# A change to a kernel

A Trainium2 kernel in Tile. Each change is traced through the code before it is run; then its result is given, and at the end why.

## The inputs

From the reference program:

~~~python
D_MODEL = 1024
BATCH = 1
SEQ = 256
DEPTH = 2
HEAD_DIM = 64
N_HEADS = D_MODEL // HEAD_DIM
N_MIXERS = 4
GROUP_HEADS = N_HEADS // N_MIXERS
GROUP_WIDTH = GROUP_HEADS * HEAD_DIM
D_FF = 4 * D_MODEL
NORM_EPS = 1e-6
Q_BLOCK = 128
NEG_INF = -1e30
FORCE = 1e30
TINY = 1e-30
N_BUCKETS = 32
MAX_DISTANCE = 128
N_BIAS_HEADS = 3 * GROUP_HEADS
MOBA_BLOCK = 256
MOBA_TOPK = 3
MOBA_Q_CHUNK = 64
NSA_KV_DIM = HEAD_DIM
CMP_LEN = 32
CMP_STRIDE = 16
CMP_HIDDEN = 256
SLC_LEN = 64
SLC_TOPN = 4
WINDOW = 512
DIFF_HALF = HEAD_DIM // 2
SPLIT_SIZES = ((GROUP_WIDTH,) * 3
               + (GROUP_WIDTH,) * 3
               + (GROUP_WIDTH,)
               + (NSA_KV_DIM,) * 6
               + (3 * GROUP_HEADS,)
               + (GROUP_WIDTH,) * 3)
D_IN = sum(SPLIT_SIZES)
kernel_name = "hybrid_sb_moba_nsa_diff_block"
_drawn_inputs = setup_inputs
def setup_inputs(seed: int = 0) -> dict:
    key = jax.random.key(seed)
    ks = jax.random.split(key, 17)
    f32 = jnp.float32
    def nrm(k, shape, scale):
        return jax.random.normal(k, shape, f32) * scale
    return {
        "x": nrm(ks[0], (BATCH, SEQ, D_MODEL), 1.0),
        "w_in": nrm(ks[1], (DEPTH, D_MODEL, D_IN), D_MODEL ** -0.5),
        "w_out": nrm(ks[2], (DEPTH, D_MODEL, D_MODEL), D_MODEL ** -0.5),
        "w_up": nrm(ks[3], (DEPTH, D_MODEL, D_FF), D_MODEL ** -0.5),
        "w_down": nrm(ks[4], (DEPTH, D_FF, D_MODEL), D_FF ** -0.5),
        "norm_attn": 1.0 + nrm(ks[5], (DEPTH, D_MODEL), 0.05),
        "norm_mlp": 1.0 + nrm(ks[6], (DEPTH, D_MODEL), 0.05),
        "cmp_pos_k": nrm(ks[7], (DEPTH, CMP_LEN, HEAD_DIM), 0.1),
        "cmp_pos_v": nrm(ks[8], (DEPTH, CMP_LEN, HEAD_DIM), 0.1),
        "cmp_k_w1": nrm(ks[9], (DEPTH, CMP_LEN * HEAD_DIM, CMP_HIDDEN), (CMP_LEN * HEAD_DIM) ** -0.5),
        "cmp_k_w2": nrm(ks[10], (DEPTH, CMP_HIDDEN, HEAD_DIM), CMP_HIDDEN ** -0.5),
        "cmp_v_w1": nrm(ks[11], (DEPTH, CMP_LEN * HEAD_DIM, CMP_HIDDEN), (CMP_LEN * HEAD_DIM) ** -0.5),
        "cmp_v_w2": nrm(ks[12], (DEPTH, CMP_HIDDEN, HEAD_DIM), CMP_HIDDEN ** -0.5),
        "diff_lambda": nrm(ks[13], (DEPTH, 4, DIFF_HALF), 0.1),
        "diff_subln": 1.0 + nrm(ks[14], (DEPTH, HEAD_DIM), 0.05),
        "rel_bias": nrm(ks[15], (N_BUCKETS, N_BIAS_HEADS), 0.2),
        "final_norm": 1.0 + nrm(ks[16], (D_MODEL,), 0.05),
    }
def setup_inputs(seed=0):
    import zlib
    import numpy as np
    out = dict(_drawn_inputs(seed))
    spreads = {}
    factors = {'cmp_pos_k': 27.529, 'cmp_pos_v': 3.232, 'diff_lambda': 11.904}
    for name, (base, spread) in spreads.items():
        noise = np.random.default_rng([zlib.crc32(name.encode()), seed]).standard_normal(out[name].shape)
        drawn = base * np.exp(spread * noise) if base else spread * noise
        out[name] = jnp.asarray(drawn.astype(out[name].dtype))
    for name, factor in factors.items():
        out[name] = (out[name] * factor).astype(out[name].dtype)
    return out
~~~

## The kernel

This version passes the check below. Parts that the changes do not touch are left out, as marked.

~~~python
# ... lines 1 to 4 stand in the diff
import concourse.tile as tile
from concourse import mybir
from concourse._compat import with_exitstack
F32 = mybir.dt.float32
F32R = mybir.dt.float32r
AF = mybir.ActivationFunctionType
ALU = mybir.AluOpType
PSUM = bass.MemoryType.PSUM
DEPTH = 2
D = 1024
# ... lines 15 to 20 stand in the diff
GROUPS = (("vg", 396), ("nqk", 512), ("sqk", 512), ("dqk", 512), ("v2", 512), ("mqk", 512))
GOFF = {}
_o = 0
for _n, _w in GROUPS:
    GOFF[_n] = _o
    _o += 8 * _w
def _columns():
    start = np.cumsum([0] + [256] * 7 + [64] * 6 + [12] + [256] * 3)
    names = ("sbq sbk sbv mbq mbk mbv nsq kc vc ks vs kw vw g dfq dfk dfv").split()
    col = {n: np.arange(start[i], start[i + 1]) for i, n in enumerate(names)}
    cat = lambda *a: np.concatenate([col[n] for n in a])
    return {"nqk": cat("nsq", "ks", "kw", "kc", "vc"), "vg": cat("sbv", "vs", "vw", "g"),
            "sqk": cat("sbq", "sbk"), "dqk": cat("dfq", "dfk"), "v2": cat("dfv", "mbv"),
            "mqk": cat("mbq", "mbk")}
C_ID, C_TRI, C_BD, C_MSB, C_S, C_VAL, C_ONE = 0, 128, 256, 384, 640, 656, 658
C_N = 659
def _constants():
# ... lines 38 to 52 left out
    large = 16 + (np.log(nf / np.float32(16)) / np.float32(math.log(8.0)) * np.float32(16)).astype(np.int32)
    bucket = np.where(n < 16, n, np.minimum(large, 31))
    hot = np.zeros((32, 512), np.float32)
    hot[bucket, np.arange(512)] = 1.0
    rows = np.zeros((12, 513), np.float32)
    rows[:, :512] = np.where(dist < 0, NEG, 0.0)[None, :]
    rows[:8, 512] = 8.0
    rows[8:, 512] = math.sqrt(32.0)
    return c, hot, rows
@with_exitstack
def trunk(ctx: ExitStack, tc: tile.TileContext, x, w_in, w_out, w_up, w_down, gains, pos, cw1, cw2,
          lamv, subln, table, fnorm, cst, hot, rows, out, dbg=None):
    nc = tc.nc
    R = lambda ap: ap.bitcast(F32R)
    F = lambda ap: ap.bitcast(F32)
    cp = ctx.enter_context(tc.tile_pool(name="consts", bufs=1))
    wp = ctx.enter_context(tc.tile_pool(name="weights", bufs=1))
    ap = ctx.enter_context(tc.tile_pool(name="acts", bufs=1))
    pp = ctx.enter_context(tc.tile_pool(name="psum", bufs=1, space=PSUM))
    def ps_acc():
        return pp.tile([128, 512], F32, name="acc", tag="acc", bufs=4)
    def ps_att():
        return pp.tile([128, 512], F32, name="att", tag="att", bufs=3)
    def ps_av():
        return pp.tile([128, 512], F32, name="av", tag="av", bufs=1)
    def t2(dt=F32):
        return ap.tile([128, 512], dt, name="t2", tag="t2", bufs=10)
    def small(n, dt=F32):
        return ap.tile([128, n], dt, name=f"sm{n}", tag=f"sm{n}", bufs=8)
    def mm(o, a, b, start, stop):
        nc.tensor.matmul(o, a, b, start=start, stop=stop, skip_group_check=True)
    cnt = [0]
    def evac(o, i):
        cnt[0] += 1
        if cnt[0] % 2:
            nc.scalar.activation(o, i, AF.Copy)
        else:
            nc.vector.tensor_copy(o, i)
    def split(hi, lo, src):
        nc.scalar.activation(hi, src, AF.Copy)
        nc.vector.tensor_sub(lo, src, F(hi))
# ... lines 94 to 98 left out
    c = cp.tile([128, C_N], F32, name="cst")
# ... lines 100 to 102 left out
    ident = c[:, C_ID:C_ID + 128]
    idr = cp.tile([128, 128], F32R, name="idr")
    nc.vector.tensor_copy(idr, ident)
    msb = cp.tile([128, 256], F32R, name="msb")
    nc.vector.tensor_copy(msb, c[:, C_MSB:C_MSB + 256])
    negone = cp.tile([128, 128], F32, name="negone")
# ... lines 109 to 111 left out
    onecol = c[:, C_ONE:C_ONE + 1]
    Bt = cp.tile([128, 12, 256], F32, name="Bt")
    Bc = cp.tile([128, 2, 4, 16], F32, name="Bc")
    lam = cp.tile([128, DEPTH], F32, name="lam")
    gsub = cp.tile([128, DEPTH], F32, name="gsub")
    def setup_bias():
        tb = ap.tile([32, 12], F32, name="tb")
        nc.scalar.dma_start(tb, table)
        ht = t2()
        nc.scalar.dma_start(ht[:32], hot)
        rt = ap.tile([12, 513], F32, name="rt", tag="rt")
        nc.scalar.dma_start(rt, rows)
        p = ps_att()
        mm(p[:12], tb, ht[:32], True, True)
        vb = t2()
        nc.vector.scalar_tensor_tensor(vb[:12], p[:12], rt[:, 512:513], rt[:, :512], op0=ALU.mult, op1=ALU.add)
        scr = nc.dram_tensor("bias_scratch", (12, 512), F32).ap()
        nc.scalar.dma_start(scr, vb[:12])
        for g in range(6):
            hk = t2()
            nc.scalar.dma_start(hk.rearrange("p (h j) -> p h j", h=2),
                                bass.AP(tensor=scr.tensor, offset=scr.offset + 2 * g * 512,
                                        ap=[[1, 128], [512, 2], [1, 256]]))
            hs = hk.rearrange("p (h j) -> p h j", h=2)
            rev = bass.AP(tensor=hs.tensor, offset=hs.offset + 255, ap=[hs.ap[0], hs.ap[1], [-1, 256]])
            nc.vector.tensor_copy(Bt[:, 2 * g:2 * g + 2, :], rev)
        nc.vector.memset(Bc, 8.0 * NEG)
        nc.vector.tensor_copy(Bc[:, 1, :, 0:15], Bt[:, 4:8, 31:256:16])
        nc.vector.tensor_copy(Bc[:, 0, :, 0:7], Bt[:, 4:8, 159:256:16])
    def setup_small():
# ... lines 142 to 145 left out
        for l in range(DEPTH):
            for i in range(2):
                b = l * 128 + i * 64
                nc.vector.scalar_tensor_tensor(scr[:, :32], lv[:, b:b + 32], 1.0, lv[:, b + 32:b + 64],
                                               op0=ALU.mult, op1=ALU.mult, accum_out=d[:, 2 * l + i:2 * l + i + 1])
        e = small(4)
        nc.scalar.activation(e, d, AF.Exp)
        for l in range(DEPTH):
            li = 0.8 - 0.6 * math.exp(-0.3 * l)
            nc.vector.scalar_tensor_tensor(lam[:, l:l + 1], e[:, 2 * l:2 * l + 1], li,
                                           e[:, 2 * l + 1:2 * l + 2], op0=ALU.add, op1=ALU.subtract)
        sl = small(2)
        nc.scalar.dma_start(sl, subln)
# ... lines 159 to 173 stand in the diff
        for t in range(2):
            for k4 in range(2):
                p = ps_att()
                for kk in range(4):
                    k = 4 * k4 + kk
                    nc.tensor.transpose(p[:, kk * 128:(kk + 1) * 128], src[t][:, k * 128:(k + 1) * 128], ident)
                for kk in range(4):
                    k = 4 * k4 + kk
                    g = gn[:, gi, k:k + 1]
                    pk = p[:, kk * 128:(kk + 1) * 128]
                    h, lo = xh[:, k, t * 128:(t + 1) * 128], xl[:, k, t * 128:(t + 1) * 128]
# ... lines 185 to 194 left out
    def make_rstd(t):
        ms = meansq(t)
        r = small(1)
        nc.gpsimd.tensor_tensor(r, ms, half, op=ALU.pow)
        return r
    def normed():
        res = []
        for t in range(2):
            r = make_rstd(t)
            xn = ap.tile([128, D], F32, name="xn", tag="xn", bufs=2)
# ... lines 205 to 241 stand in the diff
        lo = ap.tile([128, 2, 256], F32R, name="qtl", tag="qt", bufs=14)
        hf, lf = (a.rearrange("p a b -> p (a b)") for a in (h, lo))
        if scale is None:
            split(hf, lf, p)
        else:
            nc.scalar.activation(hf, p, AF.Copy, scale=scale)
            nc.vector.scalar_tensor_tensor(lf, p, scale, F(hf), op0=ALU.mult, op1=ALU.subtract)
        return h, lo
    def mm3(o, a, b, start=True, stop=True):
        mm(o, a[0], b[0], start, False)
        mm(o, a[0], b[1], False, False)
        mm(o, a[1], b[0], False, stop)
    def view(pr, f):
        return f(pr[0]), f(pr[1])
    def soft_scores(p, P, bias, scale, nm, sm):
        nc.vector.tensor_tensor_reduce(out=P, in0=p, in1=bias, scale=-scale, scalar=3e38,
                                       op0=ALU.add, op1=ALU.min, accum_out=nm)
        nc.scalar.activation(P, P, AF.Exp, bias=nm, scale=-1.0, accum_out=sm)
    def pt_blocks(P):
        p = ps_att()
        nc.tensor.transpose(p[:, 0:128], P[:, 256:384], ident)
        nc.tensor.transpose(p[:, 128:256], P[:, 0:128], ident)
        nc.tensor.transpose(p[:, 256:384], P[:, 128:256], ident)
        o = t2()
        evac(o[:, :384], p[:, :384])
        return o
    def av(oT, hh, PT, v0, v1, start, stop):
        o = oT[64 * hh:64 * hh + 64]
        mm(o[:, 0:256], v0, PT[:, 0:256], start, False)
        mm(o[:, 128:256], v1, PT[:, 256:384], False, stop)
    def to_mix(src):
        h = ap.tile([128, 256], F32R, name="mixh", tag="mix", bufs=16)
        lo = ap.tile([128, 256], F32R, name="mixl", tag="mix", bufs=16)
# ... lines 275 to 289 stand in the diff
        nc.vector.reciprocal(r, r)
        return r
    def head(pr, h, w=64):
# ... lines 293 to 341 stand in the diff
            nc.scalar.activation(y, v, AF.Ln)
            nc.scalar.activation(y, y, AF.Exp, scale=-0.5)
            w = t2()
            nc.vector.tensor_mul(w[:, :256], y, y)
            nc.vector.scalar_tensor_tensor(w[:, :256], w[:, :256], -0.5, v, op0=ALU.mult, op1=ALU.mult)
            nc.vector.scalar_tensor_tensor(y, w[:, :256], 1.5, y, op0=ALU.add, op1=ALU.mult)
# ... lines 348 to 385 stand in the diff
        pst = ap.tile([128, 2, 16], F32, name="pst", tag="pst", bufs=2)
        nc.scalar.dma_start(pst, pos[l])
        for kv in range(2):
            xm = ap.tile([128, 16, 2, 16], F32R, name="xm", tag="xm", bufs=2)
            for b in range(2):
                ps = pc[64 * kv:64 * kv + 64, b:b + 1]
                src = bass.AP(tensor=ps.tensor, offset=ps.offset, ap=[ps.ap[0], [2, 16], [16, 15]])
                xf = XF[64 * b:64 * b + 64, kv, :, 0:15]
                evac(xf, src)
            nc.vector.tensor_copy(XF[:, kv, :, 15], pst[:, kv])
            split(xm[:, :, 0, :], xm[:, :, 1, :], XF[:, kv])
# ... lines 397 to 411 stand in the diff
            for hc in range(2):
                mm(p[:, hc * 16:hc * 16 + 16], o[:32, hc * 128:(hc + 1) * 128], c[:32, C_S:C_S + 16], True, True)
            evac(Hd[:, kv * 32:(kv + 1) * 32], p[:, :32])
        H = Hd[:, :64].rearrange("p (a b) -> p a b", b=16)
        G = ap.tile([128, 4, 4, 32], F32, name="G", tag="G", bufs=1)
        nc.vector.memset(G, 0.0)
        Xh, U = t2(), t2()
        v3 = lambda a: a[:, :60].rearrange("p (a b) -> p a b", b=15)
        nc.vector.tensor_add(v3(Xh), H[:, :, 0:15], H[:, :, 15:16].to_broadcast([128, 4, 15]))
# ... lines 421 to 431 left out
        w2 = ap.tile([128, 2, 2, 64], F32, name="w2", tag="w2", bufs=2)
# ... lines 433 to 439 left out
        for i in range(2):
            r = slice(64 * i, 64 * i + 64)
            split(KC[0][r, i], KC[1][r, i], p[r, 0:16])
        p = ps_att()
        for hc in range(2):
            mm(p[:, 0:64], G[:, 2 + hc].rearrange("p a b -> p (a b)"), w2[:, 1, hc], hc == 0, hc == 1)
        VC = ap.tile([128, 64], F32, name="VC", tag="VC", bufs=2)
        evac(VC, p[:, 0:64])
        return VC
    Pc = cp.tile([128, 2, 4, 32], F32, name="Pc")
    nc.vector.memset(Pc, 0.0)
# ... lines 451 to 457 stand in the diff
            r, o = slice(64 * b, 64 * b + 64), slice(64 - 64 * b, 128 - 64 * b)
# ... lines 459 to 521 stand in the diff
        Vn = ap.tile([128, 2, 128], F32, name="Vn", tag="Vn", bufs=1)
        gates = ap.tile([128, 2, 12], F32, name="gates", tag="gates", bufs=2)
        for t in range(2):
            nc.scalar.activation(Vs[:, t], acc[t][:, 0:256], AF.Copy)
            nc.vector.tensor_copy(Vn[:, t], acc[t][:, 256:384])
# ... lines 527 to 563 stand in the diff
    def mlp(l):
        xh, xl = make_xT(2 * l + 1, [xs[:, t] for t in range(2)])
        r2 = [small(1), small(1)]
        for t in range(2):
            nc.vector.reciprocal(r2[t], meansq(t))
# ... lines 569 to 575 stand in the diff
                    mm(o, hi[:, ks], xh[:, k], c2 == 0 and k == 0, False)
                    mm(o, hi[:, ks], xl[:, k], False, False)
                    mm(o, lo[:, ks], xh[:, k], False, k == 7)
            r, s = t2(), t2()
# ... lines 580 to 599 stand in the diff
            down(j, h)
            h = nxt
        for t in range(2):
            for f in range(2):
                sl = xs[:, t, f * 512:(f + 1) * 512]
                nc.vector.scalar_tensor_tensor(sl, acc[t][f], r2[t], sl, op0=ALU.mult, op1=ALU.add)
    for l in range(DEPTH):
        mix = attention(l, make_xT(2 * l, normed()))
        out_proj(l, mix)
        mlp(l)
    fn = wp.tile([128, 2048], F32, name="wraw", tag="wraw", bufs=3)
    nc.sync.dma_start(fn[:, :D], fnorm.to_broadcast([128, D]))
    ov = out.rearrange("b (t p) d -> p (b t) d", p=128)
    for t in range(2):
        o = wp.tile([128, 2048], F32, name="wraw", tag="wraw", bufs=3)
        nc.vector.scalar_tensor_tensor(o[:, :D], xs[:, t], make_rstd(t), fn[:, :D], op0=ALU.mult, op1=ALU.mult)
        nc.sync.dma_start(ov[:, t], o[:, :D])
def layout(inputs):
    a = {k: np.asarray(v) for k, v in inputs.items()}
    col = _columns()
    w = a["w_in"].reshape(DEPTH, 8, 128, D_IN).transpose(0, 2, 1, 3)
    w_in = np.concatenate([w[..., col[n]].reshape(DEPTH, 128, -1) for n, _ in GROUPS], axis=2)
    w_up = a["w_up"].reshape(DEPTH, 8, 128, 16, 2, 128).transpose(0, 3, 2, 4, 1, 5).reshape(DEPTH, 16, 128, 2048)
    w_down = a["w_down"].reshape(DEPTH, 16, 2, 128, D).transpose(0, 1, 3, 2, 4).reshape(DEPTH, 16, 128, 2048)
    w_out = a["w_out"].reshape(DEPTH, 4, 2, 128, D).transpose(0, 1, 3, 2, 4).reshape(DEPTH, 4, 128, 2048)
    cols = lambda g: g.reshape(DEPTH, 8, 128).transpose(2, 0, 1)
    gains = np.stack([cols(a["norm_attn"]), cols(a["norm_mlp"])], axis=2).reshape(128, 2 * DEPTH, 8)
    pos = np.stack([a[f"cmp_pos_{n}"].reshape(DEPTH, 16, 128).transpose(0, 2, 1) for n in "kv"], axis=2)
    cw1 = np.stack([a[f"cmp_{n}_w1"].reshape(DEPTH, 16, 128, 256).transpose(0, 2, 1, 3).reshape(DEPTH, 128, 4096)
                    for n in "kv"], axis=1)
    cw2 = np.stack([a[f"cmp_{n}_w2"].reshape(DEPTH, 2, 128, 64).transpose(0, 2, 1, 3) for n in "kv"], axis=2)
    subln = np.concatenate([a["diff_subln"]] * 2, axis=1).T
    cst, hot, rows = _constants()
# ... lines 633 to 636 left out
def kernel(**inputs):
# ... lines 638 to 643 left out
    for name, v in layout(inputs):
        v = np.ascontiguousarray(v)
        arrays[f"in_{name}_dram"] = v
        args.append(nc.dram_tensor(f"in_{name}_dram", v.shape, _mybir.dt.from_np(v.dtype),
                                   kind="ExternalInput").ap())
    args.append(nc.dram_tensor("out_0_dram", (1, SEQ, D), _mybir.dt.float32, kind="ExternalOutput").ap())
# ... lines 650 to 653 left out
~~~

## The check

Each version is built for the chip and then run in the instruction-level simulator with its race detector on. The run must end, and the outputs must be finite and agree with the reference within bounds. A version can fail by a data race, a semaphore race, a deadlock, NaN or inf, wrong values, a read of memory that it has not written, or a refusal by the build. The simulator fills memory that was never written with NaN and refuses most reads of bytes that still belong to an earlier tile. Tile gives a tile its slot at its first write; tiles of one tag take their slots in the order in which the code first writes them, while other ready work may be reordered; a deadlock over slots is found when the kernel is built.

## Change 1, to the kernel above

~~~diff
--- before.py
+++ after.py
@@ -1,4 +1,5 @@
 import math
+from collections import deque
 from contextlib import ExitStack
 import numpy as np
 import concourse.bass as bass
@@ -15,6 +16,9 @@
 SEQ = 256
 D_IN = 2956
 EPS = 1e-6
+ACTIVE = 3
+AHEAD = 2
+SHARE = 0.8
 TINY = 1e-30
 NEG = -1e30
 N_CMP = 15
@@ -159,15 +163,45 @@
         for l in range(DEPTH):
             li = 0.8 - 0.6 * math.exp(-0.3 * l)
             nc.vector.tensor_scalar_mul(gsub[:, l:l + 1], sl[:, l:l + 1], 1.0 - li)
-    def wstream(src, n, parts):
-        raw = wp.tile([128, 2048], F32, name="wraw", tag="wraw", bufs=3)
-        nc.sync.dma_start(raw[:, :n], src)
-        m = n // parts
-        for i in range(parts):
+    class Weights:
+        def __init__(self, src, n, parts):
+            self.src, self.n, self.m, self.raw = src, n, n // parts, None
+        def load(self):
+            if self.raw is None:
+                self.raw = wp.tile([128, 2048], F32, name="wraw", tag="wraw", bufs=3)
+                nc.sync.dma_start(self.raw[:, :self.n], self.src)
+            return self.raw
+        def part(self, i):
+            raw = self.load()
             hi = wp.tile([128, 1024], F32R, name="whi", tag="whi", bufs=4)
             lo = wp.tile([128, 1024], F32R, name="wlo", tag="wlo", bufs=4)
-            split(hi[:, :m], lo[:, :m], raw[:, i * m:(i + 1) * m])
-            yield hi, lo
+            split(hi[:, :self.m], lo[:, :self.m], raw[:, i * self.m:(i + 1) * self.m])
+            return hi, lo
+    queue = deque()
+    credit = [0.0]
+    def advance(c):
+        credit[0] += c
+        while credit[0] > 0 and queue:
+            g = queue.popleft()
+            cost = next(g, None)
+            if cost is None:
+                continue
+            credit[0] -= cost
+            queue.insert(min(len(queue), ACTIVE - 1), g)
+        if not queue:
+            credit[0] = 0.0
+    def drain(done):
+        while queue and not done():
+            advance(0.5)
+    def run_steps(steps):
+        steps = list(steps)
+        ready = deque()
+        for i, (w, part, use, cost) in enumerate(steps):
+            while len(ready) < AHEAD and i + len(ready) < len(steps):
+                w2, p2 = steps[i + len(ready)][:2]
+                ready.append(w2.part(p2))
+            use(*ready.popleft())
+            advance(cost * SHARE)
     def make_xT(gi, src):
         xh = ap.tile([128, 8, 256], F32R, name="xh", tag="xh", bufs=1)
         xl = ap.tile([128, 8, 256], F32R, name="xl", tag="xl", bufs=1)
@@ -205,37 +239,32 @@
             nc.vector.tensor_scalar_mul(xn, xs[:, t], r)
             res.append(xn)
         return res
-    def wgroup(l, name):
-        n = dict(GROUPS)[name]
-        o = GOFF[name]
-        k = 0
-        for piece in range(2):
-            for hi, lo in wstream(w_in[l, :, o + piece * 4 * n:o + (piece + 1) * 4 * n], 4 * n, 2):
-                for kk in range(2):
-                    yield k, hi[:, kk * n:(kk + 1) * n], lo[:, kk * n:(kk + 1) * n]
-                    k += 1
-    def proj_tok(l, name, xT):
+    def proj(l, name, xT, tok):
         n = dict(GROUPS)[name]
         xh, xl = xT
         acc = [ps_acc(), ps_acc()]
-        ws = list(wgroup(l, name))
-        for k, wh, wl in ws:
-            for t in range(2):
-                sl = slice(t * 128, (t + 1) * 128)
-                mm(acc[t][:, :n], xh[:, k, sl], wh, k == 0, False)
-                mm(acc[t][:, :n], xl[:, k, sl], wh, False, False)
-                mm(acc[t][:, :n], xh[:, k, sl], wl, False, k == 7)
-        return acc
-    def proj_cols(l, name, xT):
-        xh, xl = xT
-        acc = [ps_acc(), ps_acc()]
-        for k, wh, wl in wgroup(l, name):
-            for b in range(4):
-                o = acc[b // 2][:, (b % 2) * 256:(b % 2 + 1) * 256]
-                bs = slice(b * 128, (b + 1) * 128)
-                mm(o, wh[:, bs], xh[:, k], k == 0 and b % 2 == 0, False)
-                mm(o, wh[:, bs], xl[:, k], False, False)
-                mm(o, wl[:, bs], xh[:, k], False, k == 7)
+        o = GOFF[name]
+        def use(k0):
+            def f(hi, lo):
+                for kk in range(2):
+                    k = k0 + kk
+                    wh, wl = hi[:, kk * n:(kk + 1) * n], lo[:, kk * n:(kk + 1) * n]
+                    if tok:
+                        for t in range(2):
+                            sl = slice(t * 128, (t + 1) * 128)
+                            mm(acc[t][:, :n], xh[:, k, sl], wh, k == 0, False)
+                            mm(acc[t][:, :n], xh[:, k, sl], wl, False, False)
+                            mm(acc[t][:, :n], xl[:, k, sl], wh, False, k == 7)
+                        continue
+                    for b in range(4):
+                        o = acc[b // 2][:, (b % 2) * 256:(b % 2 + 1) * 256]
+                        bs = slice(b * 128, (b + 1) * 128)
+                        mm(o, wh[:, bs], xh[:, k], k == 0 and b % 2 == 0, False)
+                        mm(o, wh[:, bs], xl[:, k], False, False)
+                        mm(o, wl[:, bs], xh[:, k], False, k == 7)
+            return f
+        ws = [Weights(w_in[l, :, o + i * 4 * n:o + (i + 1) * 4 * n], 4 * n, 2) for i in range(2)]
+        run_steps((ws[i // 2], i % 2, use(2 * i), 2.6 * n / 512) for i in range(4))
         return acc
     def parts(p, scale=None):
         h = ap.tile([128, 2, 256], F32R, name="qth", tag="qt", bufs=14)
@@ -275,15 +304,14 @@
         nc.scalar.activation(h, src, AF.Copy)
         nc.vector.tensor_sub(lo, src, F(h))
         return h, lo
-    def softmax_head(q, k, bias_h, scale):
+    def softmax_head(p, bias_h, scale, P, nm, sm):
+        soft_scores(p[:, 0:256], P[:, 0:256], Bt[:, bias_h, :], scale, nm[:, 1:2], sm[:, 1:2])
+        soft_scores(p[:, 256:384], P[:, 256:384], Bt[:, bias_h, 128:256], scale, nm[:, 0:1], sm[:, 0:1])
+    def scores(q, k):
         p = ps_att()
         for o, sl, n in ((0, slice(128, 256), 256), (256, slice(0, 128), 128)):
             mm3(p[:, o:o + n], view(q, lambda a: a[:, sl]), view(k, lambda a: a[:, :n]))
-        P = t2()
-        nm, sm = small(2), small(2)
-        soft_scores(p[:, 0:256], P[:, 0:256], Bt[:, bias_h, :], scale, nm[:, 1:2], sm[:, 1:2])
-        soft_scores(p[:, 256:384], P[:, 256:384], Bt[:, bias_h, 128:256], scale, nm[:, 0:1], sm[:, 0:1])
-        return P, sm
+        return p
     def recip(sm, n):
         r = small(n)
         nc.vector.tensor_scalar_max(r, sm, TINY)
@@ -293,49 +321,63 @@
         n = 128 // w
         r = slice(w * (h % n), w * (h % n) + w)
         return view(pr, lambda a: a[r, h // n])
-    def moba(q, k, V):
-        res = []
-        for pr in range(2):
-            oT = None
-            for i in range(2):
-                h = 2 * pr + i
-                P, sm = softmax_head(head(q, h), head(k, h), h, 0.125)
-                r = recip(sm, 2)
-                nc.vector.tensor_scalar_mul(P[:, 0:256], P[:, 0:256], r[:, 1:2])
-                nc.vector.tensor_scalar_mul(P[:, 256:384], P[:, 256:384], r[:, 0:1])
-                PT = pt_blocks(P)
-                if oT is None:
-                    oT = ps_av()
-                av(oT, i, PT, V[:, 0, 256 + 64 * h:256 + 64 * h + 64], V[:, 1, 256 + 64 * h:256 + 64 * h + 64],
-                   True, True)
-            res.append(to_mix(oT[:, :256]))
-        return res
-    def diff(q, k, V, l):
-        res = []
-        for pr in range(2):
-            oT = None
-            for i in range(2):
-                h = 2 * pr + i
-                sm, nm = small(4), small(4)
-                Ps = []
-                for j in range(2):
-                    P, sj = softmax_head(head(q, 2 * h + j, 32), head(k, 2 * h + j, 32), 8 + h, 32 ** -0.5)
-                    nc.vector.tensor_copy(sm[:, 2 * j:2 * j + 2], sj)
-                    Ps.append(P)
-                r = recip(sm, 4)
-                nc.vector.tensor_scalar_mul(r[:, 2:4], r[:, 2:4], lam[:, l:l + 1])
-                for t, o, n in ((1, 0, 256), (0, 256, 128)):
-                    nc.vector.tensor_scalar_mul(Ps[1][:, o:o + n], Ps[1][:, o:o + n], r[:, 2 + t:3 + t])
-                    nc.vector.scalar_tensor_tensor(Ps[0][:, o:o + n], Ps[0][:, o:o + n], r[:, t:t + 1],
-                                                   Ps[1][:, o:o + n], op0=ALU.mult, op1=ALU.subtract)
-                PT = pt_blocks(Ps[0])
-                if oT is None:
-                    oT = ps_av()
-                av(oT, i, PT, V[:, 0, 64 * h:64 * h + 64], V[:, 1, 64 * h:64 * h + 64], True, True)
+    class Out:
+        def __init__(self, finish=None):
+            self.mix, self.oT, self.left, self.finish = [None, None], [None, None], [2, 2], finish
+        def psum(self, pr):
+            if self.oT[pr] is None:
+                self.oT[pr] = ps_av()
+            return self.oT[pr]
+        def done(self, pr):
+            self.left[pr] -= 1
+            return self.left[pr] == 0
+    def moba(q, k, V, out):
+        def unit(h):
+            pr, i = h // 2, h % 2
+            p = scores(head(q, h), head(k, h))
+            yield 0.65
+            P, nm, sm = t2(), small(2), small(2)
+            softmax_head(p, h, 0.125, P, nm, sm)
+            r = recip(sm, 2)
+            nc.vector.tensor_scalar_mul(P[:, 0:256], P[:, 0:256], r[:, 1:2])
+            nc.vector.tensor_scalar_mul(P[:, 256:384], P[:, 256:384], r[:, 0:1])
+            yield 0.0
+            PT = pt_blocks(P)
+            yield 0.32
+            c0 = 256 + 64 * h
+            av(out.psum(pr), i, PT, V[:, 0, c0:c0 + 64], V[:, 1, c0:c0 + 64], True, True)
+            if out.done(pr):
+                out.mix[pr] = to_mix(out.oT[pr][:, :256])
+            yield 0.65
+        queue.extend(unit(h) for h in range(4))
+    def diff(q, k, V, l, out):
+        def unit(h):
+            pr, i = h // 2, h % 2
+            p = [scores(head(q, 2 * h + j, 32), head(k, 2 * h + j, 32)) for j in range(2)]
+            yield 1.3
+            sm, nm = small(4), small(4)
+            Ps = [t2(), t2()]
+            for j in range(2):
+                softmax_head(p[j], 8 + h, 32 ** -0.5, Ps[j], nm[:, 2 * j:2 * j + 2], sm[:, 2 * j:2 * j + 2])
+            r = recip(sm, 4)
+            nc.vector.tensor_scalar_mul(r[:, 2:4], r[:, 2:4], lam[:, l:l + 1])
+            for t, o, n in ((1, 0, 256), (0, 256, 128)):
+                nc.vector.tensor_scalar_mul(Ps[1][:, o:o + n], Ps[1][:, o:o + n], r[:, 2 + t:3 + t])
+                nc.vector.scalar_tensor_tensor(Ps[0][:, o:o + n], Ps[0][:, o:o + n], r[:, t:t + 1],
+                                               Ps[1][:, o:o + n], op0=ALU.mult, op1=ALU.subtract)
+            yield 0.0
+            PT = pt_blocks(Ps[0])
+            yield 0.32
+            av(out.psum(pr), i, PT, V[:, 0, 64 * h:64 * h + 64], V[:, 1, 64 * h:64 * h + 64], True, True)
+            yield 0.65
+            if not out.done(pr):
+                return
+            oT = out.oT[pr]
             sq = t2()
             nc.scalar.activation(sq[:, :256], oT[:, :256], AF.Square)
             mp = ps_att()
             mm(mp[:, :256], c[:, C_BD:C_BD + 128], sq[:, :256], True, True)
+            yield 0.43
             rs = t2()
             nc.vector.tensor_scalar_add(rs[:, :256], mp[:, :256], EPS)
             v, y = rs[:, :256], rs[:, 256:512]
@@ -348,38 +390,39 @@
             on = t2()
             nc.vector.scalar_tensor_tensor(on[:, :256], oT[:, :256], gsub[:, l:l + 1], y,
                                            op0=ALU.mult, op1=ALU.mult)
-            res.append(to_mix(on[:, :256]))
-        return res
-    def stick(q, k, V):
-        res = []
+            out.mix[pr] = to_mix(on[:, :256])
+            yield 0.0
+        queue.extend(unit(h) for h in range(4))
+    def stick(q, k, V, out):
         two = lambda a: a.rearrange("p (b c) -> p b c", c=256)[:, :, 0:128]
-        for pr in range(2):
-            oT = None
-            for i in range(2):
-                h = 2 * pr + i
-                qh, kh = head(q, h), head(k, h)
-                p = ps_att()
-                mm3(two(p), view(kh, lambda a: a[:, 0:128]),
-                    view(qh, lambda a: a.rearrange("p (b c) -> p b c", b=2)), True, False)
-                mm3(p[:, 128:256], view(kh, lambda a: a[:, 128:256]), view(qh, lambda a: a[:, 128:256]), False, False)
-                mm(p[:, 0:256], idr, msb, False, False)
-                a = t2()
-                nc.scalar.activation(a[:, :384], p[:, :384], AF.Abs)
-                nc.scalar.activation(a[:, :384], a[:, :384], AF.Exp, scale=-1.0)
-                nc.scalar.activation(a[:, :384], a[:, :384], AF.Ln, bias=onecol)
-                sp = t2()
-                nc.vector.scalar_tensor_tensor(sp[:, :384], p[:, :384], 0.0, a[:, :384], op0=ALU.max, op1=ALU.add)
-                mm(p[:, 0:384], c[:, C_TRI:C_TRI + 128], sp[:, :384], False, False)
-                mm(p[:, 256:384], negone, sp[:, 128:256], False, True)
-                A = t2()
-                nc.scalar.activation(A[:, :384], p[:, :384], AF.Exp)
-                if oT is None:
-                    oT = ps_av()
-                o = oT[64 * i:64 * i + 64]
-                mm(o[:, 0:256].rearrange("p (b c) -> p b c", b=2), V[:, 0, 64 * h:64 * h + 64], two(A), True, False)
-                mm(o[:, 128:256], V[:, 1, 64 * h:64 * h + 64], A[:, 128:256], False, True)
-            res.append(to_mix(oT[:, :256]))
-        return res
+        def unit(h):
+            pr, i = h // 2, h % 2
+            qh, kh = head(q, h), head(k, h)
+            p = ps_att()
+            mm3(two(p), view(kh, lambda a: a[:, 0:128]),
+                view(qh, lambda a: a.rearrange("p (b c) -> p b c", b=2)), True, False)
+            mm3(p[:, 128:256], view(kh, lambda a: a[:, 128:256]), view(qh, lambda a: a[:, 128:256]), False, False)
+            mm(p[:, 0:256], idr, msb, False, False)
+            yield 0.76
+            a = t2()
+            nc.scalar.activation(a[:, :384], p[:, :384], AF.Abs)
+            nc.scalar.activation(a[:, :384], a[:, :384], AF.Exp, scale=-1.0)
+            nc.scalar.activation(a[:, :384], a[:, :384], AF.Ln, bias=onecol)
+            sp = t2()
+            nc.vector.scalar_tensor_tensor(sp[:, :384], p[:, :384], 0.0, a[:, :384], op0=ALU.max, op1=ALU.add)
+            yield 0.0
+            mm(p[:, 0:384], c[:, C_TRI:C_TRI + 128], sp[:, :384], False, False)
+            mm(p[:, 256:384], negone, sp[:, 128:256], False, True)
+            A = t2()
+            nc.scalar.activation(A[:, :384], p[:, :384], AF.Exp)
+            yield 0.86
+            o = out.psum(pr)[64 * i:64 * i + 64]
+            mm(o[:, 0:256].rearrange("p (b c) -> p b c", b=2), V[:, 0, 64 * h:64 * h + 64], two(A), True, False)
+            mm(o[:, 128:256], V[:, 1, 64 * h:64 * h + 64], A[:, 128:256], False, True)
+            if out.done(pr):
+                out.mix[pr] = to_mix(out.oT[pr][:, :256])
+            yield 0.65
+        queue.extend(unit(h) for h in range(4))
     def compress(l, pc):
         XM = []
         XF = ap.tile([128, 2, 16, 16], F32, name="XF", tag="t2", bufs=10)
@@ -397,15 +440,16 @@
             XM.append(xm)
         Hd = t2()
         for kv in range(2):
-            acc = ps_av()
-            ic = 0
-            for piece in range(2):
-                for hi, lo in wstream(cw1[l, kv, :, piece * 2048:(piece + 1) * 2048], 2048, 2):
+            acc = ps_acc()
+            def use(i0):
+                def f(hi, lo):
                     for j in range(4):
-                        lhs = XM[kv][:, ic].rearrange("p a b -> p (a b)")
-                        mm(acc[:32, :256], lhs, hi[:, j * 256:(j + 1) * 256], ic == 0, False)
-                        mm(acc[:32, :256], lhs, lo[:, j * 256:(j + 1) * 256], False, ic == 15)
-                        ic += 1
+                        lhs = XM[kv][:, i0 + j].rearrange("p a b -> p (a b)")
+                        mm(acc[:32, :256], lhs, hi[:, j * 256:(j + 1) * 256], i0 + j == 0, False)
+                        mm(acc[:32, :256], lhs, lo[:, j * 256:(j + 1) * 256], False, i0 + j == 15)
+                return f
+            ws = [Weights(cw1[l, kv, :, i * 2048:(i + 1) * 2048], 2048, 2) for i in range(2)]
+            run_steps((ws[i // 2], i % 2, use(4 * i), 0.87) for i in range(4))
             o = t2()
             evac(o[:32, :256], acc[:32, :256])
             p = ps_att()
@@ -451,7 +495,7 @@
     KC = [cp.tile([128, 2, 16], F32R, name=f"KC{i}") for i in range(2)]
     for i in range(2):
         nc.vector.tensor_copy(KC[i], Pc[:, 0, 0, :].rearrange("p (a b) -> p a b", a=2))
-    def nsa(l, q, kp, V, gates):
+    def nsa(l, q, kp, V, gates, out):
         k = (ap.tile([128, 2, 256], F32R, name="nkh", tag="qt", bufs=14),
              ap.tile([128, 2, 256], F32R, name="nkl", tag="qt", bufs=14))
         for b in range(2):
@@ -459,63 +503,77 @@
             split(k[0][r, b], k[1][r, b], kp[r, 0:256])
             nc.scalar.activation(k[0][o, b], F(k[0][r, b]), AF.Copy)
             nc.vector.tensor_copy(k[1][o, b], F(k[1][r, b]))
-        VC = compress(l, kp[:, 256:512])
-        p = ps_att()
-        pv = p[:, 0:128].rearrange("p (t h c) -> p t h c", t=2, h=4)
-        for t in range(2):
-            for pr in range(2):
-                mm3(pv[:, t, 2 * pr:2 * pr + 2], view(q, lambda a: a[:, pr, t * 128:(t + 1) * 128]), KC)
-        S = t2()
-        s3 = S[:, 0:128].rearrange("p (a c) -> p a c", c=16)
-        nc.vector.tensor_add(S[:, 0:128], p[:, 0:128], Bc.rearrange("p t h c -> p (t h c)"))
-        mx, sm = small(8), small(8)
-        nc.vector.tensor_reduce(out=mx, in_=s3, op=ALU.max, axis=mybir.AxisListType.X)
-        nc.vector.tensor_tensor(s3, s3, mx.unsqueeze(2).to_broadcast([128, 8, 16]), op=ALU.subtract)
-        nc.scalar.activation(S[:, 0:128], S[:, 0:128], AF.Exp, scale=0.125)
-        nc.vector.tensor_reduce(out=sm, in_=s3, op=ALU.add, axis=mybir.AxisListType.X)
-        r = recip(sm, 8)
-        r3 = r.rearrange("p (t h) -> p t h", t=2)
-        nc.vector.tensor_mul(r3, r3, gates[:, :, 0:4])
-        nc.vector.tensor_mul(r3, r3, c[:, C_VAL:C_VAL + 2].unsqueeze(2).to_broadcast([128, 2, 4]))
-        nc.vector.tensor_tensor(Pc.rearrange("p t h c -> p (t h) c")[:, :, 0:16], s3,
-                                r.unsqueeze(2).to_broadcast([128, 8, 16]), op=ALU.mult)
-        p = ps_att()
-        for t in range(2):
-            nc.tensor.transpose(p[:, t * 128:(t + 1) * 128], Pc[:, t].rearrange("p h c -> p (h c)"), ident)
         PcT = ap.tile([128, 256], F32, name="PcT", tag="PcT", bufs=2)
-        evac(PcT, p[:, 0:256])
-        res = []
-        for pr in range(2):
-            oT = None
-            for i in range(2):
-                h = 2 * pr + i
-                sm, nm = small(4), small(4)
-                P = [t2(), t2()]
-                for t, n in ((1, 256), (0, 128)):
-                    p = ps_att()
-                    o = p[:, 0:2 * n].rearrange("p (b c) -> p b c", b=2)
-                    rr = slice(64 * i, 64 * i + 64)
-                    mm3(o, view(head(q, h), lambda a: a[:, t * 128:(t + 1) * 128]),
-                        view(k, lambda a: a[rr, :, 0:n]))
-                    for b in range(2):
-                        cc = 2 * t + b
-                        d = P[b][:, 0:256] if t else P[b][:, 256:384]
-                        soft_scores(o[:, b], d, Bt[:, 4 + h, 256 - n:256], 0.125, nm[:, cc:cc + 1], sm[:, cc:cc + 1])
-                r = recip(sm, 4)
-                nc.vector.tensor_mul(r.rearrange("p (t b) -> p t b", t=2), r.rearrange("p (t b) -> p t b", t=2),
-                                     gates[:, :, 4 + h:12:4])
-                if oT is None:
-                    oT = ps_av()
+        VC = []
+        def unit(h):
+            pr, i = h // 2, h % 2
+            rr = slice(64 * i, 64 * i + 64)
+            ps = []
+            for t, n in ((1, 256), (0, 128)):
+                p = ps_att()
+                o = p[:, 0:2 * n].rearrange("p (b c) -> p b c", b=2)
+                mm3(o, view(head(q, h), lambda a: a[:, t * 128:(t + 1) * 128]), view(k, lambda a: a[rr, :, 0:n]))
+                ps.append((t, n, o))
+            yield 1.0
+            sm, nm = small(4), small(4)
+            P = [t2(), t2()]
+            for t, n, o in ps:
                 for b in range(2):
-                    nc.vector.tensor_scalar_mul(P[b][:, 0:256], P[b][:, 0:256], r[:, 2 + b:3 + b])
-                    nc.vector.tensor_scalar_mul(P[b][:, 256:384], P[b][:, 256:384], r[:, b:b + 1])
-                    PT = pt_blocks(P[b])
-                    av(oT, i, PT, V[:, 0, b * 64:b * 64 + 64], V[:, 1, b * 64:b * 64 + 64], b == 0, False)
-                mm(oT[64 * i:64 * i + 64, 0:256], VC[32 * h:32 * h + 32], PcT[32 * h:32 * h + 32], False, True)
-            res.append(to_mix(oT[:, :256]))
-        return res
+                    cc = 2 * t + b
+                    d = P[b][:, 0:256] if t else P[b][:, 256:384]
+                    soft_scores(o[:, b], d, Bt[:, 4 + h, 256 - n:256], 0.125, nm[:, cc:cc + 1], sm[:, cc:cc + 1])
+            r = recip(sm, 4)
+            nc.vector.tensor_mul(r.rearrange("p (t b) -> p t b", t=2), r.rearrange("p (t b) -> p t b", t=2),
+                                 gates[:, :, 4 + h:12:4])
+            for b in range(2):
+                nc.vector.tensor_scalar_mul(P[b][:, 0:256], P[b][:, 0:256], r[:, 2 + b:3 + b])
+                nc.vector.tensor_scalar_mul(P[b][:, 256:384], P[b][:, 256:384], r[:, b:b + 1])
+            yield 0.0
+            PT = [pt_blocks(P[b]) for b in range(2)]
+            yield 0.64
+            for b in range(2):
+                av(out.psum(pr), i, PT[b], V[:, 0, b * 64:b * 64 + 64], V[:, 1, b * 64:b * 64 + 64], b == 0, False)
+            yield 1.3
+            if out.done(pr):
+                for i in range(2):
+                    h = 2 * pr + i
+                    mm(out.oT[pr][64 * i:64 * i + 64, 0:256], VC[0][32 * h:32 * h + 32], PcT[32 * h:32 * h + 32],
+                       False, True)
+                out.mix[pr] = to_mix(out.oT[pr][:, :256])
+            yield 0.86
+        def cmp():
+            p = ps_att()
+            pv = p[:, 0:128].rearrange("p (t h c) -> p t h c", t=2, h=4)
+            for t in range(2):
+                for pr in range(2):
+                    mm3(pv[:, t, 2 * pr:2 * pr + 2], view(q, lambda a: a[:, pr, t * 128:(t + 1) * 128]), KC)
+            yield 1.3
+            S = t2()
+            s3 = S[:, 0:128].rearrange("p (a c) -> p a c", c=16)
+            nc.vector.tensor_add(S[:, 0:128], p[:, 0:128], Bc.rearrange("p t h c -> p (t h c)"))
+            mx, sm = small(8), small(8)
+            nc.vector.tensor_reduce(out=mx, in_=s3, op=ALU.max, axis=mybir.AxisListType.X)
+            nc.vector.tensor_tensor(s3, s3, mx.unsqueeze(2).to_broadcast([128, 8, 16]), op=ALU.subtract)
+            nc.scalar.activation(S[:, 0:128], S[:, 0:128], AF.Exp, scale=0.125)
+            nc.vector.tensor_reduce(out=sm, in_=s3, op=ALU.add, axis=mybir.AxisListType.X)
+            r = recip(sm, 8)
+            r3 = r.rearrange("p (t h) -> p t h", t=2)
+            nc.vector.tensor_mul(r3, r3, gates[:, :, 0:4])
+            nc.vector.tensor_mul(r3, r3, c[:, C_VAL:C_VAL + 2].unsqueeze(2).to_broadcast([128, 2, 4]))
+            nc.vector.tensor_tensor(Pc.rearrange("p t h c -> p (t h) c")[:, :, 0:16], s3,
+                                    r.unsqueeze(2).to_broadcast([128, 8, 16]), op=ALU.mult)
+            yield 0.0
+            p = ps_att()
+            for t in range(2):
+                nc.tensor.transpose(p[:, t * 128:(t + 1) * 128], Pc[:, t].rearrange("p h c -> p (h c)"), ident)
+            evac(PcT, p[:, 0:256])
+            yield 0.3
+        queue.extend(unit(h) for h in range(2))
+        VC.append(compress(l, kp[:, 256:512]))
+        queue.appendleft(cmp())
+        queue.extend(unit(h) for h in range(2, 4))
     def attention(l, xT):
-        acc = proj_tok(l, "vg", xT)
+        acc = proj(l, "vg", xT, True)
         if l == 0:
             setup_bias()
         Vs = ap.tile([128, 2, 256], F32, name="Vs", tag="V", bufs=1)
@@ -527,37 +585,46 @@
             nc.scalar.activation(gates[:, t], acc[t][:, 384:396], AF.Exp, scale=-1.0)
         nc.vector.tensor_scalar_add(gates, gates, 1.0)
         nc.vector.reciprocal(gates, gates)
-        mix = {}
-        acc = proj_cols(l, "nqk", xT)
-        mix["ns"] = nsa(l, parts(acc[0]), acc[1], Vn, gates)
+        mix = {n: Out() for n in ("ns", "sb", "df", "mb")}
+        acc = proj(l, "nqk", xT, False)
+        nsa(l, parts(acc[0]), acc[1], Vn, gates, mix["ns"])
         if l == 0:
             setup_small()
-        acc = proj_cols(l, "sqk", xT)
-        mix["sb"] = stick(parts(acc[0], 0.125), parts(acc[1]), Vs)
-        acc = proj_cols(l, "dqk", xT)
+        acc = proj(l, "sqk", xT, False)
+        stick(parts(acc[0], 0.125), parts(acc[1]), Vs, mix["sb"])
+        acc = proj(l, "dqk", xT, False)
         dq, dk = parts(acc[0]), parts(acc[1])
-        acc = proj_tok(l, "v2", xT)
+        acc = proj(l, "v2", xT, True)
         V2 = ap.tile([128, 2, 512], F32, name="V2", tag="V2", bufs=1)
         for t in range(2):
             evac(V2[:, t], acc[t])
-        mix["df"] = diff(dq, dk, V2, l)
-        acc = proj_cols(l, "mqk", xT)
-        mix["mb"] = moba(parts(acc[0]), parts(acc[1]), V2)
+        diff(dq, dk, V2, l, mix["df"])
+        acc = proj(l, "mqk", xT, False)
+        moba(parts(acc[0]), parts(acc[1]), V2, mix["mb"])
         return mix
+    def mms(acc, lhs, w, first, last):
+        for t in range(2):
+            for f in range(2):
+                fs = slice(f * 512, (f + 1) * 512)
+                for i, ((h, lo), (wh, wl)) in enumerate(zip(lhs, w)):
+                    ts = slice(t * 128, (t + 1) * 128)
+                    mm(acc[t][f], h[:, ts], wh[:, fs], first and i == 0, False)
+                    mm(acc[t][f], h[:, ts], wl[:, fs], False, False)
+                    mm(acc[t][f], lo[:, ts], wh[:, fs], False, last and i == len(lhs) - 1)
     def out_proj(l, mix):
         acc = [[ps_acc() for _ in range(2)] for _ in range(2)]
         order = [("ns", 2), ("sb", 0), ("df", 3), ("mb", 1)]
         for n, (name, idx) in enumerate(order):
-            for i, (hi, lo) in enumerate(wstream(w_out[l, idx], 2048, 2)):
-                mh, ml = mix[name][i]
-                first, last = n == 0 and i == 0, n == 3 and i == 1
-                for t in range(2):
-                    ts = slice(t * 128, (t + 1) * 128)
-                    for f in range(2):
-                        fs = slice(f * 512, (f + 1) * 512)
-                        mm(acc[t][f], mh[:, ts], hi[:, fs], first, False)
-                        mm(acc[t][f], ml[:, ts], hi[:, fs], False, False)
-                        mm(acc[t][f], mh[:, ts], lo[:, fs], False, last)
+            w = Weights(w_out[l, idx], 2048, 2)
+            m = mix[name].mix
+            if n < 3:
+                for i in range(2):
+                    drain(lambda: m[i] is not None)
+                    mms(acc, [m[i]], [w.part(i)], n == 0 and i == 0, False)
+                    advance(2.6 * SHARE)
+            else:
+                drain(lambda: m[1] is not None)
+                mms(acc, m, [w.part(i) for i in range(2)], False, True)
         for t in range(2):
             for f in range(2):
                 nc.vector.tensor_add(xs[:, t, f * 512:(f + 1) * 512], acc[t][f], xs[:, t, f * 512:(f + 1) * 512])
@@ -569,7 +636,9 @@
         acc = [[ps_acc() for _ in range(2)] for _ in range(2)]
         def up(j):
             p = ps_att()
-            for c2, (hi, lo) in enumerate(wstream(w_up[l, j], 2048, 2)):
+            w = Weights(w_up[l, j], 2048, 2)
+            for c2 in range(2):
+                hi, lo = w.part(c2)
                 o = p[:, c2 * 256:(c2 + 1) * 256]
                 for k in range(8):
                     ks = slice(k * 128, (k + 1) * 128)
@@ -580,20 +649,17 @@
             nc.scalar.activation(r, p, AF.Relu)
             nc.vector.scalar_tensor_tensor(s, p, 0.0, r, op0=ALU.max, op1=ALU.mult)
             hh, hl = t2(F32R), t2(F32R)
-            nc.scalar.activation(hh, s, AF.Copy)
-            nc.vector.tensor_sub(hl, s, F(hh))
+            split(hh, hl, s)
             return hh, hl
         def down(j, h):
-            hh, hl = h
-            for c2, (hi, lo) in enumerate(wstream(w_down[l, j], 2048, 2)):
-                first, last = j == 0 and c2 == 0, j == 15 and c2 == 1
-                for t in range(2):
-                    ts = slice(c2 * 256 + t * 128, c2 * 256 + (t + 1) * 128)
-                    for f in range(2):
-                        fs = slice(f * 512, (f + 1) * 512)
-                        mm(acc[t][f], hh[:, ts], hi[:, fs], first, False)
-                        mm(acc[t][f], hl[:, ts], hi[:, fs], False, False)
-                        mm(acc[t][f], hh[:, ts], lo[:, fs], False, last)
+            w = Weights(w_down[l, j], 2048, 2)
+            lhs = [(h[0][:, i * 256:(i + 1) * 256], h[1][:, i * 256:(i + 1) * 256]) for i in range(2)]
+            ws = [w.part(i) for i in range(2)]
+            if j < 15:
+                for i in range(2):
+                    mms(acc, lhs[i:i + 1], ws[i:i + 1], j == 0 and i == 0, False)
+            else:
+                mms(acc, lhs, ws, False, True)
         h = up(0)
         for j in range(16):
             nxt = up(j + 1) if j < 15 else None
~~~

### Trace

1. Inventory, in the diff's order.
- Imports and constants: `deque`, `ACTIVE = 3`, `AHEAD = 2`, `SHARE = 0.8`.
- `wstream` becomes `Weights`, with tags wraw (3), whi (4) and wlo (4). `queue`, `credit`, `advance`, `drain` and `run_steps` are new.
- `proj_tok` and `proj_cols` merge into `proj`, on acc banks (4).
- `softmax_head` is split into `scores` (att, 3) and the softmax part.
- `Out` holds the av bank (1) and the mix tiles. `moba`, `diff` and `stick` become generators.
- `compress` accumulates in acc instead of av and calls `run_steps`.
- `nsa` gets `unit` and `cmp` generators, with PcT shared between them.
- `attention`, `out_proj` and the MLP use the new helpers.

2. `run_steps`, four steps. At i=0 `ready` takes parts 0 and 1, and `use` gets part 0. At i=1 it holds part 1, and `i + len(ready)` = 2 adds part 2. At i=2 it adds part 3. At i=3 it adds nothing, since 3+1 = 4. Each `use` gets its own part. At most two hi/lo pairs are outstanding against 4 slots, and a raw tile serves two consecutive parts. The order is sound.

3. `proj`. The name `o` is GOFF outside and a PSUM view inside `f`. The inner `o` is local to `f`, so the slices in `ws` keep the offset. The call `use(2 * i)` gives k0 = 0, 2, 4, 6, hence k 0..7. The first write has start at k=0, and for columns only at b%2==0, so the bank's bits are cleared once per bank. The second half then overwrites on clear bits, as the Trainium skill's page "PSUM — Partial Sum Buffer" describes. The token form reorders only terms of a sum.

4. `compress` on acc. For kv, `use(4 * i)` gives i0 = 0, 4, 8, 12, so start falls at 0 and stop at 15. The chunk index matches the old `ic`. The closure's `kv` is consumed inside the same iteration, because `run_steps` is called there. Banks: kp (acc[1]) plus one acc per kv stay within 4.

5. `nsa` order. Does every generator meet its inputs written? The code does:
`queue.extend(unit(h) for h in range(2))`
`VC.append(compress(l, kp[:, 256:512]))`
`queue.appendleft(cmp())`
`queue.extend(unit(h) for h in range(2, 4))`.
The last stage of a pair's second unit reads `VC[0]` and `PcT`. The only writer of PcT is `evac(PcT, p[:, 0:256])`, in the third stage of `cmp`. Nothing in `unit` checks that `cmp` has reached it, so credits decide the order.

6. Run by hand, layer 0. During the vg and nqk projections the queue is empty, so `if not queue: credit[0] = 0.0` leaves 0. Compress makes 8 advances of 0.87*0.8 = 0.696. The stages of u0 and u1 cost 1.0, 0.0, 0.64, 1.3, 0.86.
- Advance 1: 0.696, u0 scores, -0.304.
- Advance 2: 0.392, u1 scores, -0.608.
- Advance 3: 0.088, u0 softmax (0), u1 softmax (0), u0 transposes 0.64, -0.552.
- Advance 4: 0.144, u1 transposes, -0.496.
- Advance 5: 0.2, u0 av, -1.1.
- Advance 6: -0.404, nothing runs.
- Advance 7: 0.292, u1 av, -1.008.
- Advance 8: -0.312, nothing runs.
Is `VC[0]` indexed while empty? No: both units stand just before their last stage when compress returns, and `VC.append` follows. That suspicion closes.

7. The queue is now [cmp, u0, u1, u2, u3] with credit -0.312. `setup_small` does not touch it. The sqk projection advances by 2.6*0.8 = 2.08 per step.
- First advance: 1.768. `cmp` stage 1 (scores against KC) costs 1.3, leaving 0.468. Insertion at index 2 gives [u0, u1, cmp, u2, u3]. Credit is positive, so u0's last stage runs: `out.done(0)` takes left from 2 to 1 and is false. It yields 0.86, leaving -0.392. Queue: [u1, cmp, u0, u2, u3].
- Second advance: 1.688. u1's last stage runs: `out.done(0)` takes left to 0 and is true. It issues
`mm(out.oT[pr][64 * i:64 * i + 64, 0:256], VC[0][32 * h:32 * h + 32], PcT[32 * h:32 * h + 32], False, True)`.
`cmp` has done stage 1 only. The softmax and `evac(PcT, ...)` are not yet issued.

8. Does anything else write PcT earlier? It is `ap.tile([128, 256], F32, name="PcT", tag="PcT", bufs=2)`, created in this call, and has no memset. `Pc` is zeroed, but it is another tile. In layer 0 PcT's buffer has no earlier owner either. Tile tracks dependencies in code order, so a writer coded later cannot feed this read; it becomes a write after the read. The matmul reads a tile that has no write and therefore no slot. Rounding cannot alter this: the smallest margins in step 6 are 0.088 and 0.144. Moving the start of the read by reordering cannot help, since the order is fixed while tracing.

9. av tag, one slot. Under rotation the av stages come as u0, u1, u2, u3. In `diff`, unit 2's first write of the next av tile is coded before unit 1's `Square` and `on` reads of the old one. Those reads do not depend on unit 2, and other ready work may go ahead of the held write, so there is no cycle at this place. att has 3 slots, while `diff` and the ns units take 2 each. Each is released by a softmax that needs t2 (10), with three units holding six P tiles. That leaves room and no cycle appears.

10. qt has 14 slots: ns 4, sb 4, df 4, mb 4. The last group waits for ns units already queued ahead. mix has 16 slots for 4 heads groups x 2 pairs x 2, exactly 16. In `out_proj` the `drain` lambdas are evaluated at once, so `i` and `m` are right. `mms` with j==15 gives each acc bank its two halves in turn, with stop on the last, and first is False there. The MLP `split` is the same pair of instructions.

11. Weighing. The certain fault is the read of PcT by u1's last stage in layer 0, before its only writer has been issued. It holds on every schedule. A builder could instead stumble over a tile used before its slot exists, as a refusal or a slot cycle, but the nature of the fault is a read of unwritten memory. NaN downstream would follow only if that read were let through. The forecast is a failure by reading memory never written.

Verdict before the run: it reads memory that it has not written, or goes out of bounds (chance of passing: 4 in 100).

### Result

The version read memory that it had not written, or went out of bounds.

~~~text
RuntimeError: Attempt to read data for sbuf tensor PcT_416 (id: 71) accessed memory that's uninitialized
~~~

## Trying a fix

Steps 7 and 8 found this fault: `PcT_416` in the message is the `PcT` tile that the second unit's last stage reads before `evac(PcT, p[:, 0:256])` is coded. The repair must finish `cmp` first; the line `queue.appendleft(cmp())` is where its order is lost.

~~~diff
--- before.py
+++ after.py
@@ -571,5 +571,6 @@
         queue.extend(unit(h) for h in range(2))
         VC.append(compress(l, kp[:, 256:512]))
-        queue.appendleft(cmp())
+        for _ in cmp():
+            pass
         queue.extend(unit(h) for h in range(2, 4))
     def attention(l, xT):
~~~

`cmp` now runs all its stages after `compress` has written `KC`, and before any later `advance` can reach a unit's last stage. By the credits, both early units then hold no att bank, so its two att tiles fit in 3 slots. The removed costs shift later interleaving; counted by hand, stick holds at most three att tiles and no t2 write closes a cycle. A miscounted slot cycle in a later layer is the remaining risk, judged small. Chance of passing: 88 in 100.

The patched version passed the check.

The run confirms that tracing `cmp` to its end before the next `advance` cures the read; the patched version was not run on a chip. The patch gives up the credit-paced interleaving of `cmp`, and its costs of 1.3 and 0.3 are no longer charged. A check in `unit` before the last stage, which yields until `cmp` has finished, would be another place to mend. The slot counts of the forecast are supported for this order only.

## Why change 1 failed

The deciding rule is that a read takes its value from writes coded before it, together with the simulator's refusal of unwritten bytes. Before the change, straight-line code placed the evac of the compressed probabilities ahead of every head.

A chip would meet the fault as well (not run): by the code the matmul reads whatever bytes lie in that SBUF, so pair 0 of the ns output would be wrong.

The trace in hindsight. Step 7 decided it, on the credit count of step 6; the values of both agree when recounted. Step 8 is false in one clause, "has no write and therefore no slot": the build placed the tile, and the fault came in the run. That also settles step 11's doubt, since neither a build refusal nor a slot cycle came first.

The patched version passed, so no second fault showed behind the read. Its order differs from the failing version's, because `cmp` no longer takes turns in the queue. The slot arguments of steps 9 and 10 are borne out for that order, and not for every order the credits could give.

To carry over. When straight-line code becomes generators run by credits, take each tile written in one generator and read in another or in the code outside it, and run the queue by hand to see whether the writer's stage is issued first; being put at the head of the queue gives one turn, not completion.
